# A change to a kernel

A Trainium2 kernel in raw Bass. Each change is traced through the code before it is run; then its result is given, and at the end why.

## The inputs

From the reference program:

~~~python
D_MODEL = 1024
BATCH = 1
SEQ = 512
DEPTH = 1
CHUNK = 64
Q_BLOCK = 128
D_CONV = D_MODEL // 2
CONV_WIDTH = 31
N_DIFF_HEADS = 4
DIFF_HEAD_DIM = 64
VALUE_HEAD_DIM = 2 * DIFF_HEAD_DIM
D_ATTN = N_DIFF_HEADS * VALUE_HEAD_DIM
D_IN = 2 * D_CONV + 3 * D_ATTN
REL_BUCKETS = 32
REL_MAX_DIST = 128
N_EXPERTS = 32
TOP_K = 4
D_FF = D_MODEL
SWIGLU_LIMIT = 7.0
SWIGLU_ALPHA = 1.702
MOE_BLOCK = 128
EPS = 1e-5
kernel_name = "hybrid_conv_diffattn_moe_block"
_drawn_inputs = setup_inputs
def setup_inputs(seed: int = 0) -> dict:
    key = jax.random.key(seed)
    ks = jax.random.split(key, 21)
    f32 = jnp.float32
    def nrm(k, shape, scale):
        return jax.random.normal(k, shape, f32) * scale
    return {
        "x": nrm(ks[0], (BATCH, SEQ, D_MODEL), 1.0),
        "norm_mix_g": 1.0 + nrm(ks[1], (DEPTH, D_MODEL), 0.02),
        "w_in": nrm(ks[2], (DEPTH, D_MODEL, D_IN), D_MODEL ** -0.5),
        "conv_w": nrm(ks[3], (DEPTH, CONV_WIDTH, D_CONV), CONV_WIDTH ** -0.5),
        "conv_b": nrm(ks[4], (DEPTH, D_CONV), 0.01),
        "conv_ln_g": 1.0 + nrm(ks[5], (DEPTH, D_CONV), 0.02),
        "conv_ln_b": nrm(ks[6], (DEPTH, D_CONV), 0.01),
        "q_norm_g": 1.0 + nrm(ks[7], (DEPTH, 2, DIFF_HEAD_DIM), 0.02),
        "k_norm_g": 1.0 + nrm(ks[8], (DEPTH, 2, DIFF_HEAD_DIM), 0.02),
        "lambda_qk": nrm(ks[9], (DEPTH, 4, DIFF_HEAD_DIM), 0.1),
        "subln_g": 1.0 + nrm(ks[10], (DEPTH, VALUE_HEAD_DIM), 0.02),
        "rel_bias": nrm(ks[11], (REL_BUCKETS, N_DIFF_HEADS), 0.5),
        "w_out": nrm(ks[12], (DEPTH, D_CONV + D_ATTN, D_MODEL), (D_CONV + D_ATTN) ** -0.5),
        "norm_ffn_g": 1.0 + nrm(ks[13], (DEPTH, D_MODEL), 0.02),
        "router_w": nrm(ks[14], (DEPTH, D_MODEL, N_EXPERTS), D_MODEL ** -0.5),
        "router_b": nrm(ks[15], (DEPTH, N_EXPERTS), 0.01),
        "w_gate_up": nrm(ks[16], (DEPTH, N_EXPERTS, D_MODEL, 2 * D_FF), D_MODEL ** -0.5),
        "b_gate_up": nrm(ks[17], (DEPTH, N_EXPERTS, 2 * D_FF), 0.01),
        "w_down": nrm(ks[18], (DEPTH, N_EXPERTS, D_FF, D_MODEL), D_FF ** -0.5),
        "b_down": nrm(ks[19], (DEPTH, N_EXPERTS, D_MODEL), 0.01),
    }
def setup_inputs(seed=0):
    import zlib
    import numpy as np
    out = dict(_drawn_inputs(seed))
    spreads = {}
    factors = {'conv_b': 3.393, 'conv_ln_b': 3.882, 'router_b': 3.047, 'b_gate_up': 8.0, 'b_down': 8.0}
    for name, (base, spread) in spreads.items():
        noise = np.random.default_rng([zlib.crc32(name.encode()), seed]).standard_normal(out[name].shape)
        drawn = base * np.exp(spread * noise) if base else spread * noise
        out[name] = __import__('jax').numpy.asarray(drawn.astype(out[name].dtype))
    for name, factor in factors.items():
        out[name] = (out[name] * factor).astype(out[name].dtype)
    return out
~~~

## The kernel

This version passes the check below. Parts that the changes do not touch are left out, as marked.

~~~python
import math
from contextlib import ExitStack
import concourse.bass as bass
from concourse import mybir
F32 = mybir.dt.float32
F32R = mybir.dt.float32r
I32 = mybir.dt.int32
U32 = mybir.dt.uint32
ALU = mybir.AluOpType
ACT = mybir.ActivationFunctionType
AX = mybir.AxisListType
P = 128
S, D = 512, 1024
T, KT = S // P, D // P
DC = 512
TAPS = 31
H, DH, DV = 4, 64, 128
BUCKETS, CHUNK = 32, 64
E, TOPK, FF = 32, 4, 1024
LIMIT, ALPHA = 7.0, 1.702
EPS = 1e-5
LAMBDA_INIT = 0.8 - 0.6 * math.exp(-0.3 * 0)
SCALE = DH ** -0.5
MASKED = -1e30
EXTRA = S * TOPK // P
ITEMS = E + EXTRA
PLACES = ITEMS + 4
NOWHERE = 1 << 20
REL = S + P
CW = 2048
RING, FRONT_RING, HI = 12, 6, 3
# ... lines 32 to 37 stand in the diff
    exact = half // 2
    table = np.zeros((BUCKETS, REL), np.float32)
    for i in range(REL - 1):
        rel = i - (S - 1)
# ... lines 42 to 50 left out
def build(nc, x, norm_mix_g, w_in, conv_w, conv_b, conv_ln_g, conv_ln_b, q_norm_g, k_norm_g,
# ... lines 52 to 54 left out
    with ctx:
        base = (nc.sbuf_base + 63) // 64 * 64
        def at(name, shape, dt, offset):
            return nc.alloc_sbuf_tensor_at(name, shape, dt, offset=base + offset)
        def sem(name):
            return ctx.enter_context(nc.semaphore(name))
        ring = at("ring", [P, RING, CW], F32, 0)
# ... lines 62 to 67 stand in the diff
        inv_dc = at("inv_dc", [P, P], F32, c0 + 1536)
        ones = at("ones", [P, P], F32, c0 + 2048)
        expert_of = at("expert_of", [P, P], F32, c0 + 2560)
        sel_up = at("sel_up", [P, P], F32R, c0 + 3072)
# ... lines 72 to 75 left out
        cw_sb = at("cw_sb", [P, 4, TAPS], F32, c0 + 5504)
# ... lines 77 to 80 left out
        qg, kg, sg = vecs[:, 20:21], vecs[:, 21:22], vecs[:, 22:23]
        eps, spare = vecs[:, 23:24], vecs[:, 29:30]
        lam2, rlam = vecs[:, 24:26], vecs[:, 26:28]
        stat = at("stat", [P, 48], F32, c0 + 6176)
        ss1, rstd1 = stat[:, 0:4], stat[:, 4:8]
        ss2, rstd2 = stat[:, 8:12], stat[:, 12:16]
        so, rstdo = stat[:, 16:32], stat[:, 32:48]
# ... lines 88 to 95 left out
        bias_hi = at("bias_hi", [P, H, S], F32R, up)
        bias_lo = at("bias_lo", [P, H, S], F32R, up + 8192)
        xs = at("xs", [P, T, D], F32, up + 16384)
        qT = at("qT", [P, H, S], F32, up + 16384)
        kT = at("kT", [P, H, S], F32, up + 24576)
        v_tok = at("v_tok", [P, T, DC], F32, up + 32768)
        pd = at("pd", [P, 2, S], F32, up + 40960)
        pdT = at("pdT", [P, 2, S], F32, up + 45056)
        rows_st = at("rows_st", [P, H, REL], F32, up + 32768)
        oneh = at("oneh", [BUCKETS, REL], F32, up + 43008)
        tab_b = at("tab_b", [BUCKETS, H, P], F32, up + 45568)
        tab = at("tab", [BUCKETS, H], F32, up + 47616)
        lqk = at("lqk", [P, 4, DH], F32, up + 47648)
        h1 = at("h1", [P, T, D], F32, r0)
        uT_hi = at("uT_hi", [P, KT, S], F32R, r0 + 16384)
        uT_lo = at("uT_lo", [P, KT, S], F32R, r0 + 32768)
        PAD = TAPS - 1
        u_pad = at("u_pad", [P, 4, S + PAD], F32, r0 + 49152)
        std = at("std", [P, S], F32, r0 + 49152)
        q_tok = at("q_tok", [P, T, DC], F32, r0 + 57856)
        sig_g = at("sig_g", [P, 4, S], F32, r0 + 57856)
        o_tok = at("o_tok", [P, T, DC], F32, r0 + 57856)
        acc = at("acc", [P, 4, S], F32, r0 + 66048)
        k_tok = at("k_tok", [P, T, DC], F32, r0 + 74240)
        bias_raw = at("bias_raw", [P, H, S], F32, r0 + 74240)
        prob = at("prob", [P, 2, 2, S], F32, r0 + 74240)
        ln_tmp = at("ln_tmp", [P, 4, S], F32, r0 + 24576)
        no_token = at("no_token", [P, P, 2], I32, r0 + 66048)
        junk = at("junk", [P, S], F32, r0 + 40960)
        cw_raw = at("cw_raw", [TAPS, DC], F32, r0 + 58880)
        lprod = at("lprod", [P, 2, DH], F32, r0 + 57856)
# ... lines 127 to 132 stand in the diff
        k0 = r0 + 78336
        lg = at("lg", [P, T, E], F32, k0)
        onehj = at("onehj", [P, 2, TOPK, E], F32, c0 + 3072)
# ... lines 136 to 160 left out
        psum = ctx.enter_context(nc.psum_tensor("psum", [P, 8 * 512], F32))
        def bank(i, n=1):
            return psum[:, i * 512:(i + n) * 512]
# ... lines 164 to 166 left out
        x_loaded = [sem(f"x_loaded{t}") for t in range(T)]
        slot_loaded = [sem(f"slot_loaded{s}") for s in range(RING)]
        tab_loaded, gmix_loaded, small_loaded = sem("tab_loaded"), sem("gmix_loaded"), sem("small_loaded")
        g_ffn_loaded, braw_loaded = sem("g_ffn_loaded"), sem("braw_loaded")
# ... lines 171 to 185 stand in the diff
            sem("scores_done"), sem("max_ready"), sem("exp_done"), sem("pd_ready"))
        pdT_done, pdT_evac, pv_done, o_evac, o_std, o_scaled = (
            sem("pdT_done"), sem("pdT_evac"), sem("pv_done"), sem("o_evac"), sem("o_std"), sem("o_scaled"))
        oT_done, oT_hi, mix_attn, tile_done, h1_conv = (
            sem("oT_done"), sem("oT_hi"), sem("mix_attn"), sem("tile_done"), sem("h1_conv"))
# ... lines 191 to 209 left out
        gate_ready, lin_ready, sig_ready, act_ready = (
            sem("gate_ready"), sem("lin_ready"), sem("sig_ready"), sem("act_ready"))
        aT_done, aT_hi_done, aT_ready, y_ready = (
            sem("aT_done"), sem("aT_hi_done"), sem("aT_ready"), sem("y_ready"))
        gd_ready, gdT_done, gdT_evac, bias_dn_done, bias_dn_added, bhl_pad = (
            sem("gd_ready"), sem("gdT_done"), sem("gdT_evac"), sem("bias_dn_done"), sem("bias_dn_added"),
            sem("bhl_pad"))
# ... lines 217 to 230 stand in the diff
            return (body + number // PER_ITEM + FRONT_USES[slot(number)] + 1) * 16
        def chunk(body, number):
            return body * PER_ITEM + number + N_FRONT
# ... lines 234 to 236 left out
        consts_total, small_total = [0], [0]
        block = ctx.enter_context(nc.Block())
        @block.sync
        def _(sp):
            for t in range(T):
# ... lines 242 to 262 stand in the diff
            def load_down(number, expert, j):
                src = w_down[expert, j * 2 * P:(j + 1) * 2 * P, :].rearrange("(k p) n -> p k n", p=P)
                sp.dma_start(ring[:, slot(number), :].rearrange("p (k n) -> p k n", k=2),
                             src).then_inc(slot_loaded[slot(number)], 16)
            sp.wait_ge(pv_done, len(units))
            for m in range(2 * UP + DOWN):
                if m == PER_ITEM - 3:
                    sp.wait_ge(hn_stored, 16 * T)
                if m == PER_ITEM - 1:
                    sp.wait_ge(xg_loaded, 16)
# ... lines 273 to 279 stand in the diff
                else:
                    load_down(m, 0, m - 2 * UP)
            sp.wait_ge(items_ready, 1)
            last = sp.value_load(last_item_i[0:1, 0:1], min_val=E - 1, max_val=ITEMS - 1)
# ... lines 284 to 304 left out
        def _(pool):
            n = 0
            def const(ins):
                nonlocal n
                n += 1
                ins.then_inc(consts, 1)
                pool.wait_ge(consts, n)
            const(nc.gpsimd.memset(ident[:, :], 0.0))
            const(nc.gpsimd.memset(tri[:, :], 1.0))
            const(nc.gpsimd.affine_select(out=ident[:, :], in_=ident[:, :], compare_op=ALU.not_equal,
# ... lines 315 to 321 stand in the diff
            const(nc.gpsimd.memset(no_token[:, :, 0:1], NOWHERE))
            const(nc.gpsimd.memset(no_token[:, :, 1:2], 0))
            for b in range(3):
                const(nc.gpsimd.memset(thr[b * E:(b + 1) * E], float(P * (b + 1))))
# ... lines 326 to 424 left out
            last = pool.value_load(last_item_i[0:1, 0:1], min_val=E - 1, max_val=ITEMS - 1)
# ... lines 426 to 437 left out
            pool.wait_ge(next_slots, last * 16)
            pool.sem_inc(pool_passed, 1)
        @block.scalar
        def _(act):
            act.dma_start(tab[:, :], rel_bias).then_inc(tab_loaded, 16)
# ... lines 443 to 463 stand in the diff
                act.wait_ge(xT_done, k + 1)
                nc.scalar.activation(uT_hi[:, k, :], bank(k), ACT.Copy, scale=gmix[:, k:k + 1]).then_inc(uhi_done, 1)
# ... lines 466 to 491 stand in the diff
                    act.wait_ge(qk_evac, (which * T + t) * (2 * H + 1) + 1)
                    for m in range(2 * H):
                        nc.scalar.activation(bank(first_bank + t)[:, m * DH:(m + 1) * DH], bank(first_bank + t)[:, m * DH:(m + 1) * DH],
                                             ACT.Square, accum_out=qk_ss[:, which, t * 8 + m:t * 8 + m + 1]).then_inc(qk_evac, 1)
                act.wait_ge(qk_evac, (which + 1) * T * (2 * H + 1))
                nc.scalar.activation(qk_rstd[:, which, :], qk_ss[:, which, :], ACT.Sqrt, bias=eps,
                                     scale=1.0 / DH).then_inc(qk_std, 1)
# ... lines 499 to 513 stand in the diff
                nk = (qb + 1) * P
                act.wait_ge(max_ready, i + 1)
                if i >= 2:
# ... lines 517 to 531 stand in the diff
            def deviation():
                act.wait_ge(var_done, 1)
                nc.scalar.activation(std[:, :], bank(7), ACT.Sqrt, bias=eps).then_inc(std_done, 1)
            def silu():
                act.wait_ge(normed, 1)
                for c in range(4):
                    nc.scalar.activation(ln_tmp[:, c, :], acc[:, c, :], ACT.Silu, bias=ln_b[:, c:c + 1],
# ... lines 539 to 565 stand in the diff
            act.dma_start(g_ffn[:, :], norm_ffn_g.partition_broadcast(P)).then_inc(g_ffn_loaded, 16)
            for t in range(T):
                act.wait_ge(oT_done, t + 1)
                nc.scalar.activation(uT_hi[:, 4:8, t * P:(t + 1) * P], bank(t).rearrange("p (h c) -> p h c", h=H),
                                     ACT.Copy, scale=sg).then_inc(oT_hi, 1)
# ... lines 571 to 678 left out
        def _(dve):
            steps = 0
            def link(ins):
                nonlocal steps
                steps += 1
                ins.then_inc(dve_step, 1)
                dve.wait_ge(dve_step, steps)
            TT = nc.vector.tensor_tensor
# ... lines 687 to 702 stand in the diff
                dve.wait_ge(uhi_done, k + 1)
                STT(out=uT_lo[:, k, :], in0=bank(k), scalar=gmix[:, k:k + 1], in1=uT_hi[:, k, :].bitcast(F32),
                    op0=ALU.mult, op1=ALU.subtract).then_inc(u_ready, 1)
            lo_front(1)
            dve.wait_ge(small_loaded, 16 * small_total[0])
# ... lines 708 to 734 stand in the diff
                    else:
                        dve.wait_ge(conv_dve, dve_taps.index((c, w - 1)) + 1)
                        STT(out=acc[:, c, :], in0=u_pad[:, c, w:w + S], scalar=cw_sb[:, c, w:w + 1],
                            in1=acc[:, c, :], op0=ALU.mult, op1=ALU.add).then_inc(conv_dve, 1)
                    tap += 1
            def qk_scale(which, tok):
                dve.wait_ge(qk_std, which + 1)
                link(nc.vector.reciprocal(qk_rstd[:, which, :], qk_rstd[:, which, :]))
# ... lines 743 to 790 stand in the diff
            def norm():
                dve.wait_ge(std_done, 1)
                dve.wait_ge(squared, 1)
                link(nc.vector.reciprocal(std[:, :], std[:, :]))
                TT(acc[:, :, :], acc[:, :, :], std[:, :].unsqueeze(1).to_broadcast([P, 4, S]), ALU.mult).then_inc(normed, 1)
            def conv_lo():
                dve.wait_ge(conv_hi, 1)
                TT(uT_lo[:, 0:4, :], ln_tmp[:, :, :], uT_hi[:, 0:4, :].bitcast(F32), ALU.subtract).then_inc(mix_conv, 1)
            def add_tile(j):
                n, t = j // T, j % T
                if t < T - 1:
                    dve.wait_ge(tile_done, n * (T - 1) + t + 1)
                else:
# ... lines 804 to 810 stand in the diff
                    row_max(i + 1)
# ... lines 812 to 818 stand in the diff
                add_tile(j)
            dve.wait_ge(o_std, 1)
            link(nc.vector.reciprocal(rstdo[:, :], rstdo[:, :]))
            link(TS(rstdo[:, :], rstdo[:, :], 1.0 - LAMBDA_INIT, None, ALU.mult))
# ... lines 823 to 826 left out
            for t in range(T):
                cols = slice(t * P, (t + 1) * P)
# ... lines 829 to 990 left out
            last = dve.value_load(last_item_i[0:1, 0:1], min_val=E - 1, max_val=ITEMS - 1)
# ... lines 992 to 1000 left out
        def _(pe):
            MM = nc.tensor.matmul
            def split_mm(o, s_hi, s_lo, m_hi, m_lo, first, last):
                MM(o, s_hi, m_hi, start=first, stop=False)
# ... lines 1005 to 1021 stand in the diff
                for h in range(H):
                    if which == 1:
                        pe.wait_ge(qT_evac, h + 1)
                    for t in range(T):
# ... lines 1026 to 1066 stand in the diff
                if i >= 2:
                    pe.wait_ge(exp_done, 2 * (i - 1))
                for m in range(2):
                    o = bank(2 * (i % 2) + m)[:, 0:nk]
# ... lines 1071 to 1073 left out
                    ins = MM(o, ident_r[:, :], bias_lo[:, h, S - nk:S], start=False, stop=True)
                ins.then_inc(scores_done, 1)
            pe.wait_ge(kT_evac, H)
            pe.wait_ge(v_evac, T)
# ... lines 1078 to 1085 stand in the diff
                pe.wait_ge(squared, 1)
                for c in range(4):
                    ins = MM(bank(7), inv_dc[:, :], ln_tmp[:, c, :], start=(c == 0), stop=(c == 3))
# ... lines 1089 to 1095 stand in the diff
                                   first=(kk == 0), last=(kk == 3))
                if done is not None:
                    ins.then_inc(done, 1)
            def tile_of_conv(j):
                if j == 0:
                    pe.wait_ge(mix_conv, 1)
                else:
                    pe.wait_ge(h1_conv, j)
# ... lines 1104 to 1121 stand in the diff
                ins.then_inc(pv_done, 1)
            for i in range(len(units)):
# ... lines 1124 to 1129 stand in the diff
                    tile_of_conv(i - FIRST_TILE)
                pe.wait_ge(pd_ready, i + 1)
                if i >= 2:
                    pe.wait_ge(pdT_evac, i - 1)
                for kb in range(qb + 1):
                    ins = nc.tensor.transpose(bank(4 + i % 2)[:, kb * P:(kb + 1) * P], pd[:, i % 2, kb * P:(kb + 1) * P], ident[:, :])
                ins.then_inc(pdT_done, 1)
                if i >= 1:
                    values(i - 1)
            values(len(units) - 1)
            for j in range(len(units) - FIRST_TILE, 2 * T - 1):
# ... lines 1141 to 1320 left out
~~~

## The check

Each version is built for the chip and then run in the instruction-level simulator with its race detector on. The run must end, and the outputs must be finite and agree with the reference within bounds. A version can fail by a data race, a semaphore race, a deadlock, NaN or inf, wrong values, a read of memory that it has not written, or a refusal by the build. The simulator fills memory that was never written with NaN and refuses most reads of bytes that still belong to an earlier tile.

## Change 1, to the kernel above

~~~diff
--- before.py
+++ after.py
@@ -32,6 +32,7 @@
 N_FRONT = 14
 PER_ITEM = 12
 UP, DOWN = 8, 4
+PE_TAPS = CW // P
 def bucket_onehot():
     import numpy as np
     half = BUCKETS // 2
@@ -62,6 +63,7 @@
         wlo = at("wlo", [P, RING, CW], F32R, 0)
         whi = at("whi", [P, HI, CW], F32R, RING * CW * 4)
         c0 = (RING + HI) * CW * 4
+        diag = at("diag", [P, PE_TAPS, P], F32, 5 * CW * 4)
         ident = at("ident", [P, P], F32, c0)
         ident_r = at("ident_r", [P, P], F32R, c0 + 512)
         tri = at("tri", [P, P], F32, c0 + 1024)
@@ -127,6 +129,7 @@
         qk_ss = at("qk_ss", [P, 2, 32], F32, c0 + 3072)
         qk_rstd = at("qk_rstd", [P, 2, 32], F32, c0 + 3328)
         att = at("att", [P, 2, 8], F32, c0 + 3584)
+        inv_sum = at("inv_sum", [P, T * H], F32, c0 + 3648)
         hn = at("hn", [P, T, D], F32, r0 + 49152)
         hnT = at("hnT", [P, 2, KT * P], F32, r0 + 66048)
         g_ffn = at("g_ffn", [P, D], F32, r0 + 74240)
@@ -171,15 +174,18 @@
         bias_stored, bias_loaded = sem("bias_stored"), sem("bias_loaded")
         table_filled, hn_stored = sem("table_filled"), sem("hn_stored")
         consts, cast_step, dve_step, act_step = sem("consts"), sem("cast_step"), sem("dve_step"), sem("act_step")
-        ss1_done, xs_done, xT_done, uhi_done, u_ready = (
-            sem("ss1_done"), sem("xs_done"), sem("xT_done"), sem("uhi_done"), sem("u_ready"))
+        eps_set, xs_done, xT_done, uhi_done, u_ready = (
+            sem("eps_set"), sem("xs_done"), sem("xT_done"), sem("uhi_done"), sem("u_ready"))
         tab_ready, brow_done, brow_evac, bias_masked, bhi_done, bias_split = (
             sem("tab_ready"), sem("brow_done"), sem("brow_evac"), sem("bias_masked"), sem("bhi_done"),
             sem("bias_split"))
         lam_sum, lam_exp = sem("lam_sum"), sem("lam_exp")
         hi_ready, lo_ready, chunk_used = sem("hi_ready"), sem("lo_ready"), sem("chunk_used")
-        a_evac, g_sig, conv_in, conv_dve = sem("a_evac"), sem("g_sig"), sem("conv_in"), sem("conv_dve")
+        g_sig, conv_in, conv_dve = sem("g_sig"), sem("conv_in"), sem("conv_dve")
         cw_turned, cw_ready = sem("cw_turned"), sem("cw_ready")
+        diag_ready, conv_pe, conv_sum = sem("diag_ready"), sem("conv_pe"), sem("conv_sum")
+        table_set, rstd1_root, rstd1_ready, qg_scaled, inv_ready = (
+            sem("table_set"), sem("rstd1_root"), sem("rstd1_ready"), sem("qg_scaled"), sem("inv_ready"))
         qk_evac, v_evac, qk_std, qk_scaled = sem("qk_evac"), sem("v_evac"), sem("qk_std"), sem("qk_scaled")
         qkT_done, qT_evac, kT_evac = sem("qkT_done"), sem("qT_evac"), sem("kT_evac")
         scores_done, max_ready, exp_done, pd_ready = (
@@ -217,14 +223,20 @@
         pool_passed = sem("pool_passed")
         out_stored = sem("out_stored")
         W_OUT = [(0, 0), (1, 0), (0, 1), (1, 1)]
-        dve_taps = [(c, w) for pair in ((2, 0), (3, 1)) for w in range(TAPS) for c in pair]
+        ROW_BANK, U_BANK = (3, 4, 6, 7), (0, 1, 4, 5)
+        FIRST_PE_TAP = TAPS - PE_TAPS
+        dve_taps = [(c, w) for w in range(TAPS) for c in (0, 1)]
+        dve_taps += [(2, 0), (3, 0)] + [(c, w) for w in range(1, FIRST_PE_TAP) for c in (2, 3)]
+        dve_taps += [(2, w) for w in range(FIRST_PE_TAP, TAPS)]
         DVE_TAPS = len(dve_taps)
-        MEAN, CENTRE, SQUARE, VARIANCE, DEVIATION, NORM, SILU, SPLIT, FIRST_TILE = 5, 6, 6, 7, 7, 8, 9, 10, 11
-        TAPS_BESIDE = 6
+        MEAN, CENTRE, SQUARE, VARIANCE, DEVIATION, NORM, SILU, SPLIT, FIRST_TILE = 6, 6, 6, 7, 7, 8, 8, 9, 10
+        TAPS_BESIDE = 5
+        PE_TAPS_BESIDE = (0, 4, 4, 4, 4)
         HI13 = FIRST_TILE + T
         LOGITS, RANKS = (2, 4, 5, 6), (3, 7, 2, 4)
         units = [(qb, h) for qb in range(T) for h in range(H)]
-        FRONT_USES = [sum(c % FRONT_RING == s for c in range(N_FRONT)) for s in range(RING)]
+        FRONT_SLOT = [0, 1, 2, 3, 4, 5, 0, 1, 2, 3, 4, 0, 1, 2]
+        FRONT_USES = [FRONT_SLOT.count(s) for s in range(RING)]
         def slot(number):
             return (number + FRONT_RING) % RING
         def loads(body, number):
@@ -242,21 +254,24 @@
                 sp.dma_start(h1[:, t, :], x[t * P:(t + 1) * P, :]).then_inc(x_loaded[t], 16)
             for c in range(N_FRONT):
                 if c == FRONT_RING:
-                    sp.wait_ge(brow_evac, 2 * H)
+                    sp.wait_ge(brow_evac, H + 1)
                     sp.dma_start(bias_rows.rearrange("h (p c) -> p h c", p=P), rows_st[:, :, :]).then_inc(bias_stored, 16)
                     sp.wait_ge(bias_stored, 16)
                     sp.dma_start(bias_raw[:, :, :], bias_rows[:, P - 1:P - 1 + P * (REL - 1)]
                                  .rearrange("h (p c) -> p h c", c=REL - 1)[:, :, 0:S]).then_inc(bias_loaded, 16)
                 if c >= FRONT_RING:
-                    sp.wait_ge(chunk_used, c - FRONT_RING + 1)
-                if c < 10:
+                    sp.wait_ge(chunk_used, max(b for b in range(c) if FRONT_SLOT[b] == FRONT_SLOT[c]) + 1)
+                if c < 4:
+                    first = (c % 2) * DC + (c // 2) * 256
+                    src, parts = w_in[:, first:first + 256], KT
+                elif c < 10:
                     g, kh = c // 2, c % 2
-                    src = w_in[kh * 512:(kh + 1) * 512, g * DC:(g + 1) * DC]
+                    src, parts = w_in[kh * 512:(kh + 1) * 512, g * DC:(g + 1) * DC], 4
                 else:
                     n, kh = W_OUT[c - 10]
-                    src = w_out[kh * 512:(kh + 1) * 512, n * 512:(n + 1) * 512]
-                sp.dma_start(ring[:, c % FRONT_RING, :].rearrange("p (k n) -> p k n", k=4),
-                             src.rearrange("(k p) n -> p k n", p=P)).then_inc(slot_loaded[c % FRONT_RING], 16)
+                    src, parts = w_out[kh * 512:(kh + 1) * 512, n * 512:(n + 1) * 512], 4
+                sp.dma_start(ring[:, FRONT_SLOT[c], :].rearrange("p (k n) -> p k n", k=parts),
+                             src.rearrange("(k p) n -> p k n", p=P)).then_inc(slot_loaded[FRONT_SLOT[c]], 16)
             def load_up(number, expert, k):
                 sp.dma_start(ring[:, slot(number), :], w_gate_up[expert, k * P:(k + 1) * P, :]
                              ).then_inc(slot_loaded[slot(number)], 16)
@@ -273,7 +288,7 @@
                 if m >= PER_ITEM:
                     sp.wait_ge(chunk_used, chunk(0, m) - PER_ITEM + 1)
                 elif m >= FRONT_RING:
-                    last = max(c for c in range(N_FRONT) if c % FRONT_RING == slot(m))
+                    last = max(c for c in range(N_FRONT) if FRONT_SLOT[c] == slot(m))
                     sp.wait_ge(chunk_used, last + 1)
                 if m < 2 * UP:
                     load_up(m, m // UP, m % UP)
@@ -315,7 +330,6 @@
                                           fill=1.0, base=0, pattern=[[-1, P]], channel_multiplier=1))
             const(nc.gpsimd.affine_select(out=tri[:, :], in_=tri[:, :], compare_op=ALU.is_gt,
                                           fill=0.0, base=0, pattern=[[1, P]], channel_multiplier=-1))
-            const(nc.gpsimd.memset(eps, EPS))
             const(nc.gpsimd.memset(u_pad[:, :, 0:PAD], 0.0))
             const(nc.gpsimd.memset(inv_dc[:, :], 1.0 / DC))
             const(nc.gpsimd.memset(ones[:, :], 1.0))
@@ -443,21 +457,20 @@
             act.dma_start(oneh[:, :], onehot).then_inc(tab_loaded, 16)
             with nc.allow_non_contiguous_dma(reason="a vector of 4 KB, once"):
                 act.dma_start(gmix, norm_mix_g.rearrange("(k p) -> p k", p=P)).then_inc(gmix_loaded, 16)
-            act.wait_ge(consts, consts_total[0])
+            act.wait_ge(table_set, 1)
+            nc.scalar.activation(spare, spare, ACT.Sqrt).then_inc(table_set, 1)
             for t in range(T):
                 act.wait_ge(x_loaded[t], 16)
                 nc.scalar.activation(xs[:, t, :], h1[:, t, :], ACT.Square, accum_out=ss1[:, t:t + 1]).then_inc(act_step, 1)
-            act.wait_ge(act_step, T)
-            nc.scalar.activation(rstd1[:, :], ss1[:, :], ACT.Sqrt, bias=eps, scale=1.0 / D).then_inc(ss1_done, 1)
-            for h in range(H):
-                act.wait_ge(brow_done, h + 1)
-                nc.scalar.activation(rows_st[:, h, 0:512], bank(h), ACT.Copy).then_inc(brow_evac, 1)
-                nc.scalar.activation(rows_st[:, h, 512:REL], bank(4 + h)[:, 0:REL - 512], ACT.Copy).then_inc(brow_evac, 1)
+                act.wait_ge(act_step, t + 1)
+                if t == 0:
+                    act.wait_ge(eps_set, 1)
+                nc.scalar.activation(rstd1[:, t:t + 1], ss1[:, t:t + 1], ACT.Sqrt, bias=eps, scale=1.0 / D).then_inc(rstd1_root, 1)
             def hi_front(c):
-                act.wait_ge(slot_loaded[c % FRONT_RING], 16 * (c // FRONT_RING + 1))
+                act.wait_ge(slot_loaded[FRONT_SLOT[c]], 16 * FRONT_SLOT[:c + 1].count(FRONT_SLOT[c]))
                 if c >= HI:
                     act.wait_ge(chunk_used, c - HI + 1)
-                nc.scalar.activation(whi[:, c % HI, :], ring[:, c % FRONT_RING, :], ACT.Copy).then_inc(hi_ready, 1)
+                nc.scalar.activation(whi[:, c % HI, :], ring[:, FRONT_SLOT[c], :], ACT.Copy).then_inc(hi_ready, 1)
             hi_front(0)
             act.wait_ge(gmix_loaded, 16)
             for k in range(KT):
@@ -466,26 +479,36 @@
             hi_front(1)
             hi_front(2)
             nc.scalar.activation(ident_r[:, :], ident[:, :], ACT.Copy).then_inc(cast_step, 1)
-            act.wait_ge(bias_masked, 1)
-            nc.scalar.activation(bias_hi[:, :, :], bias_raw[:, :, :], ACT.Copy).then_inc(bhi_done, 1)
+            for h in range(H):
+                act.wait_ge(brow_done, h + 1)
+                nc.scalar.activation(rows_st[:, h, 0:512], bank(ROW_BANK[h]), ACT.Copy).then_inc(brow_evac, 1)
+            nc.scalar.activation(rows_st[:, :, 512:REL], bank(5).rearrange("p (h c) -> p h c", h=H), ACT.Copy).then_inc(brow_evac, 1)
             hi_front(3)
+            def diagonals():
+                act.wait_ge(cw_ready, 1)
+                act.wait_ge(chunk_used, 6)
+                for n in range(PE_TAPS):
+                    w = FIRST_PE_TAP + n
+                    nc.scalar.activation(diag[:, n, :], ident[:, :], ACT.Copy,
+                                         scale=cw_sb[:, 3, w:w + 1]).then_inc(diag_ready, 1)
             act.wait_ge(chunk_used, 2)
-            for c in range(4):
-                nc.scalar.activation(u_pad[:, c, PAD:PAD + S], bank(c), ACT.Copy).then_inc(a_evac, 1)
+            act.wait_ge(lam_sum, 1)
+            for c in range(2):
+                nc.scalar.activation(sig_g[:, c, :], bank(2 + c), ACT.Sigmoid).then_inc(g_sig, 1)
             hi_front(4)
             hi_front(5)
             act.wait_ge(chunk_used, 4)
-            act.wait_ge(cw_turned, 1)
-            act.wait_ge(lam_sum, 1)
-            for c in range(4):
-                nc.scalar.activation(sig_g[:, c, :], bank(4 + c), ACT.Sigmoid).then_inc(g_sig, 1)
+            for c in range(2):
+                nc.scalar.activation(sig_g[:, 2 + c, :], bank(6 + c), ACT.Sigmoid).then_inc(g_sig, 1)
             hi_front(6)
+            act.wait_ge(bias_masked, 1)
+            nc.scalar.activation(bias_hi[:, :, :], bias_raw[:, :, :], ACT.Copy).then_inc(bhi_done, 1)
             hi_front(7)
             def qk_out(which, tok, first_bank, used):
                 act.wait_ge(chunk_used, used)
                 for t in range(T):
                     if which == 0 and t == 0:
-                        act.wait_ge(conv_in, 1)
+                        act.wait_ge(conv_in, 4)
                     if which == 1 and t == 0:
                         act.wait_ge(bias_split, 1)
                     nc.scalar.activation(tok[:, t, :], bank(first_bank + t), ACT.Copy).then_inc(qk_evac, 1)
@@ -499,15 +522,19 @@
             hi_front(8)
             qk_out(0, q_tok, 0, 6)
             hi_front(9)
-            hi_front(10)
             qk_out(1, k_tok, 4, 8)
-            hi_front(11)
+            diagonals()
+            act.wait_ge(qg_scaled, 1)
             for h in range(H):
                 act.wait_ge(qkT_done, h + 1)
                 nc.scalar.activation(qT[:, h, :], bank(4 + h), ACT.Copy, scale=qg).then_inc(qT_evac, 1)
             act.wait_ge(chunk_used, 10)
             for t in range(T):
                 nc.scalar.activation(v_tok[:, t, :], bank(t), ACT.Copy).then_inc(v_evac, 1)
+            for h in range(H):
+                act.wait_ge(qkT_done, H + h + 1)
+                nc.scalar.activation(kT[:, h, :], bank(4 + h), ACT.Copy, scale=kg).then_inc(kT_evac, 1)
+            act.wait_ge(lam_sum, 1)
             nc.scalar.activation(lam2[:, :], lam2[:, :], ACT.Exp).then_inc(lam_exp, 1)
             def exps(i):
                 qb, h = units[i]
@@ -517,15 +544,17 @@
                     act.wait_ge(pd_ready, i - 1)
                 for m in range(2):
                     nc.scalar.activation(prob[:, i % 2, m, 0:nk], bank(2 * (i % 2) + m)[:, 0:nk], ACT.Exp,
-                                         bias=att[:, i % 2, 2 + m:3 + m], scale=SCALE,
+                                         bias=att[:, i % 2, 2 + m:3 + m],
                                          accum_out=att[:, i % 2, 4 + m:5 + m]).then_inc(exp_done, 1)
-            def o_out(qb):
-                act.wait_ge(pv_done, H * (qb + 1))
-                nc.scalar.activation(o_tok[:, qb, :], bank(6), ACT.Copy).then_inc(o_evac, 1)
-                act.wait_ge(o_evac, qb * (H + 1) + 1)
-                for h in range(H):
-                    nc.scalar.activation(junk[:, h * DV:(h + 1) * DV], o_tok[:, qb, h * DV:(h + 1) * DV],
-                                         ACT.Square, accum_out=so[:, qb * H + h:qb * H + h + 1]).then_inc(o_evac, 1)
+            def o_out(i):
+                qb, h = units[i]
+                cols = slice(h * DV, (h + 1) * DV)
+                act.wait_ge(pv_done, i + 1)
+                act.wait_ge(inv_ready, i + 1)
+                nc.scalar.activation(o_tok[:, qb, cols], bank(6)[:, cols], ACT.Copy,
+                                     scale=inv_sum[:, i:i + 1]).then_inc(o_evac, 1)
+                nc.scalar.activation(junk[:, cols], bank(6)[:, cols], ACT.Square, scale=inv_sum[:, i:i + 1],
+                                     accum_out=so[:, i:i + 1]).then_inc(o_evac, 1)
             def square_centred():
                 act.wait_ge(centred, 1)
                 nc.scalar.activation(ln_tmp[:, :, :], acc[:, :, :], ACT.Square).then_inc(squared, 1)
@@ -539,27 +568,26 @@
                                          scale=ln_g[:, c:c + 1]).then_inc(silu_done, 1)
                 act.wait_ge(silu_done, 4)
                 nc.scalar.activation(uT_hi[:, 0:4, :], ln_tmp[:, :, :], ACT.Copy).then_inc(conv_hi, 1)
-            beside = {SQUARE: square_centred, DEVIATION: deviation, SILU: silu, HI13: lambda: hi_front(13)}
+            beside = {0: lambda: hi_front(10), 1: lambda: hi_front(11), 2: lambda: hi_front(12),
+                      SQUARE: square_centred, DEVIATION: deviation, SILU: silu, HI13: lambda: hi_front(13)}
             exps(0)
             for i in range(len(units)):
                 qb, h = units[i]
                 if i + 1 < len(units):
                     exps(i + 1)
-                if i == 1:
-                    hi_front(12)
                 act.wait_ge(pdT_done, i + 1)
                 if i >= 2:
                     act.wait_ge(pv_done, i - 1)
                 nc.scalar.activation(pdT[:, i % 2, 0:(qb + 1) * P], bank(4 + i % 2)[:, 0:(qb + 1) * P],
                                      ACT.Copy).then_inc(pdT_evac, 1)
-                if h == 0 and qb > 0:
-                    o_out(qb - 1)
+                if i > 0:
+                    o_out(i - 1)
                 if i in beside:
                     beside[i]()
             if len(units) <= HI13:
                 hi_front(13)
-            o_out(T - 1)
-            act.wait_ge(o_evac, T * (H + 1))
+            o_out(len(units) - 1)
+            act.wait_ge(o_evac, 2 * len(units))
             nc.scalar.activation(rstdo[:, :], so[:, :], ACT.Sqrt, bias=eps, scale=1.0 / DV).then_inc(o_std, 1)
             act.wait_ge(mix_conv, 1)
             act.wait_ge(pd_ready, len(units))
@@ -687,16 +715,18 @@
             TS = nc.vector.tensor_scalar
             STT = nc.vector.scalar_tensor_tensor
             COPY = nc.vector.tensor_copy
+            nc.vector.memset(spare, 1.0).then_inc(table_set, 1)
+            nc.vector.memset(eps, EPS).then_inc(eps_set, 1)
+            for t in range(T):
+                dve.wait_ge(rstd1_root, t + 1)
+                link(nc.vector.reciprocal(rstd1[:, t:t + 1], rstd1[:, t:t + 1]))
+                TS(xs[:, t, :], h1[:, t, :], rstd1[:, t:t + 1], None, ALU.mult).then_inc(xs_done, 1)
             dve.wait_ge(tab_loaded, 32)
             for h in range(H):
-                TS(tab_b[:, h, :], tab[:, h:h + 1].to_broadcast([BUCKETS, P]), 1.0 / SCALE, None, ALU.mult).then_inc(tab_ready, 1)
-            dve.wait_ge(ss1_done, 1)
-            link(nc.vector.reciprocal(rstd1[:, :], rstd1[:, :]))
-            for t in range(T):
-                TS(xs[:, t, :], h1[:, t, :], rstd1[:, t:t + 1], None, ALU.mult).then_inc(xs_done, 1)
+                COPY(tab_b[:, h, :], tab[:, h:h + 1].to_broadcast([BUCKETS, P])).then_inc(tab_ready, 1)
             def lo_front(c):
                 dve.wait_ge(hi_ready, c + 1)
-                TT(wlo[:, c % FRONT_RING, :], ring[:, c % FRONT_RING, :], whi[:, c % HI, :].bitcast(F32),
+                TT(wlo[:, FRONT_SLOT[c], :], ring[:, FRONT_SLOT[c], :], whi[:, c % HI, :].bitcast(F32),
                    ALU.subtract).then_inc(lo_ready, 1)
             lo_front(0)
             for k in range(KT):
@@ -708,27 +738,26 @@
             lq = lqk[:, :, :].rearrange("p (a b) d -> p a b d", b=2)
             link(TT(lprod[:, :, :], lq[:, :, 0, :], lq[:, :, 1, :], ALU.mult))
             nc.vector.tensor_reduce(out=lam2[:, :], in_=lprod[:, :, :], axis=AX.X, op=ALU.add).then_inc(lam_sum, 1)
+            lo_front(2)
             dve.wait_ge(cw_turned, 1)
-            COPY(cw_sb[:, :, :], bank(4)[:, 0:4 * 32].rearrange("p (c w) -> p c w", c=4)[:, :, 0:TAPS]).then_inc(cw_ready, 1)
-            dve.wait_ge(bias_loaded, 16)
-            nc.vector.memset(bias_raw[0:CHUNK, :, S - CHUNK:S], MASKED / SCALE).then_inc(bias_masked, 1)
-            lo_front(2)
-            dve.wait_ge(bhi_done, 1)
-            TT(bias_lo[:, :, :], bias_raw[:, :, :], bias_hi[:, :, :].bitcast(F32), ALU.subtract).then_inc(bias_split, 1)
+            COPY(cw_sb[:, :, :], bank(2)[:, 0:4 * 32].rearrange("p (c w) -> p c w", c=4)[:, :, 0:TAPS]).then_inc(cw_ready, 1)
+            TS(qg, qg, SCALE, None, ALU.mult).then_inc(qg_scaled, 1)
             lo_front(3)
-            lo_front(4)
-            lo_front(5)
-            dve.wait_ge(g_sig, 4)
-            dve.wait_ge(a_evac, 4)
-            TT(u_pad[:, :, PAD:], u_pad[:, :, PAD:], sig_g[:, :, :], ALU.mult).then_inc(conv_in, 1)
+            def gated(c):
+                dve.wait_ge(g_sig, c + 1)
+                TT(u_pad[:, c, PAD:], bank(U_BANK[c]), sig_g[:, c, :], ALU.mult).then_inc(conv_in, 1)
+            def split_bias():
+                dve.wait_ge(bhi_done, 1)
+                TT(bias_lo[:, :, :], bias_raw[:, :, :], bias_hi[:, :, :].bitcast(F32), ALU.subtract).then_inc(bias_split, 1)
             tap = 0
             def conv(count):
                 nonlocal tap
                 for c, w in dve_taps[tap:tap + count]:
                     if tap == 0:
-                        dve.wait_ge(conv_in, 1)
                         dve.wait_ge(cw_ready, 1)
                         dve.wait_ge(table_filled, 16)
+                    if w == 0:
+                        dve.wait_ge(conv_in, c + 1)
                     if w == 0:
                         TS(acc[:, c, :], u_pad[:, c, 0:S], cw_sb[:, c, 0:1], cb[:, c:c + 1], ALU.mult,
                            ALU.add).then_inc(conv_dve, 1)
@@ -743,48 +772,56 @@
                 v = tok[:, :, :].rearrange("p t (m d) -> p (t m) d", d=DH)
                 TT(v, v, qk_rstd[:, which, :].unsqueeze(2).to_broadcast([P, T * 2 * H, DH]),
                    ALU.mult).then_inc(qk_scaled, 1)
+            gated(0)
+            gated(1)
+            conv(4)
+            lo_front(4)
+            conv(18)
+            dve.wait_ge(bias_loaded, 16)
+            nc.vector.memset(bias_raw[0:CHUNK, :, S - CHUNK:S], MASKED).then_inc(bias_masked, 1)
+            gated(2)
+            gated(3)
+            lo_front(5)
+            conv(6)
             lo_front(6)
-            conv(20)
+            conv(10)
+            split_bias()
             lo_front(7)
             conv(20)
             lo_front(8)
-            conv(18)
+            conv(6)
             qk_scale(0, q_tok)
             lo_front(9)
-            conv(18)
-            lo_front(10)
-            conv(16)
+            conv(12)
             qk_scale(1, k_tok)
-            lo_front(11)
-            for h in range(H):
-                dve.wait_ge(qkT_done, H + h + 1)
-                TS(kT[:, h, :], bank(4 + h), kg, None, ALU.mult).then_inc(kT_evac, 1)
+            conv(2)
             dve.wait_ge(lam_exp, 1)
-            link(nc.vector.memset(rlam[:, 0:1], 1.0))
             link(TT(rlam[:, 1:2], lam2[:, 1:2], lam2[:, 0:1], ALU.subtract))
             link(TS(rlam[:, 1:2], rlam[:, 1:2], LAMBDA_INIT, None, ALU.subtract))
             def row_max(i):
                 qb, h = units[i]
                 nk = (qb + 1) * P
                 dve.wait_ge(scores_done, i + 1)
-                link(nc.vector.tensor_reduce(
-                    out=att[:, i % 2, 0:2],
+                nc.vector.tensor_reduce(
+                    out=att[:, i % 2, 2:4],
                     in_=bank(2 * (i % 2), 2).rearrange("p (m k) -> p m k", m=2)[:, :, 0:nk],
-                    axis=AX.X, op=ALU.max))
-                TS(att[:, i % 2, 2:4], att[:, i % 2, 0:2], -SCALE, None, ALU.mult).then_inc(max_ready, 1)
+                    axis=AX.X, op=ALU.max, negate=True).then_inc(max_ready, 1)
             def difference(i):
                 qb, h = units[i]
                 nk = (qb + 1) * P
                 dve.wait_ge(exp_done, 2 * i + 2)
-                link(nc.vector.reciprocal(att[:, i % 2, 6:8], att[:, i % 2, 4:6]))
-                link(TT(att[:, i % 2, 6:8], att[:, i % 2, 6:8], rlam[:, :], ALU.mult))
+                link(nc.vector.reciprocal(att[:, i % 2, 6:7], att[:, i % 2, 5:6]))
+                link(TS(att[:, i % 2, 7:8], att[:, i % 2, 4:5], att[:, i % 2, 6:7], rlam[:, 1:2], ALU.mult, ALU.mult))
                 if i == 0:
                     dve.wait_ge(bias_stored, 16)
                 if i >= 2:
                     dve.wait_ge(pdT_done, i - 1)
-                link(TS(pd[:, i % 2, 0:nk], prob[:, i % 2, 1, 0:nk], att[:, i % 2, 7:8], None, ALU.mult))
-                STT(out=pd[:, i % 2, 0:nk], in0=prob[:, i % 2, 0, 0:nk], scalar=att[:, i % 2, 6:7],
-                    in1=pd[:, i % 2, 0:nk], op0=ALU.mult, op1=ALU.add).then_inc(pd_ready, 1)
+                STT(out=pd[:, i % 2, 0:nk], in0=prob[:, i % 2, 1, 0:nk], scalar=att[:, i % 2, 7:8],
+                    in1=prob[:, i % 2, 0, 0:nk], op0=ALU.mult, op1=ALU.add).then_inc(pd_ready, 1)
+                nc.vector.reciprocal(inv_sum[:, i:i + 1], att[:, i % 2, 4:5]).then_inc(inv_ready, 1)
+            def add_pe_taps():
+                dve.wait_ge(conv_pe, 1)
+                TT(acc[:, 3, :], bank(7), acc[:, 3, :], ALU.add).then_inc(conv_sum, 1)
             def centre():
                 dve.wait_ge(mean_done, 1)
                 TT(acc[:, :, :], acc[:, :, :], bank(7).unsqueeze(1).to_broadcast([P, 4, S]), ALU.subtract).then_inc(centred, 1)
@@ -804,7 +841,11 @@
                     dve.wait_ge(chunk_used, 10 + n + 1)
                 cols = slice(n * 512, (n + 1) * 512)
                 TT(h1[:, t, cols], bank(7), h1[:, t, cols], ALU.add).then_inc(h1_conv, 1)
-            beside = {CENTRE: centre, NORM: norm, SPLIT: conv_lo, 13: lambda: lo_front(12)}
+            def conv_end():
+                conv(DVE_TAPS)
+                add_pe_taps()
+            beside = {MEAN - 1: conv_end, CENTRE: centre, CENTRE + 1: lambda: lo_front(10), NORM: norm, SPLIT: conv_lo,
+                      SPLIT + 1: lambda: lo_front(11), 13: lambda: lo_front(12)}
             row_max(0)
             for i in range(len(units)):
                 if i + 1 < len(units):
@@ -812,7 +853,8 @@
                 if i > FIRST_TILE:
                     add_tile(i - FIRST_TILE - 1)
                 difference(i)
-                conv(TAPS_BESIDE if i < MEAN else DVE_TAPS)
+                if i < MEAN - 1:
+                    conv(TAPS_BESIDE)
                 if i in beside:
                     beside[i]()
             for j in range(len(units) - FIRST_TILE - 1, 2 * T - 2):
@@ -1005,17 +1047,15 @@
                 MM(o, s_lo, m_hi, start=False, stop=False)
                 return MM(o, s_hi, m_lo, start=False, stop=last)
             pe.wait_ge(consts, consts_total[0])
-            pe.wait_ge(tab_ready, H)
-            for h in range(H):
-                MM(bank(h), tab_b[:, h, :], oneh[:, 0:512], start=True, stop=True)
-                MM(bank(4 + h)[:, 0:REL - 512], tab_b[:, h, :], oneh[:, 512:REL], start=True, stop=True).then_inc(brow_done, 1)
-            for k in range(KT):
-                if k == 0:
-                    pe.wait_ge(brow_evac, 2 * H)
-                    pe.wait_ge(xs_done, T)
-                for t in range(T):
+            for t in range(T):
+                pe.wait_ge(xs_done, t + 1)
+                for k in range(KT):
                     ins = nc.tensor.transpose(bank(k)[:, t * P:(t + 1) * P], xs[:, t, k * P:(k + 1) * P], ident[:, :])
-                ins.then_inc(xT_done, 1)
+                    if t == T - 1:
+                        ins.then_inc(xT_done, 1)
+            def bias_row(h):
+                MM(bank(ROW_BANK[h]), tab_b[:, h, :], oneh[:, 0:512], start=True, stop=True)
+                MM(bank(5)[:, h * P:(h + 1) * P], tab_b[:, h, :], oneh[:, 512:REL], start=True, stop=True).then_inc(brow_done, 1)
             def turn_qk(which, tok):
                 pe.wait_ge(qk_scaled, which + 1)
                 pe.wait_ge(qk_evac, 2 * T * (2 * H + 1))
@@ -1026,41 +1066,64 @@
                         ins = nc.tensor.transpose(bank(4 + h)[:, t * P:(t + 1) * P],
                                                   tok[:, t, h * 2 * DH:(h + 1) * 2 * DH], ident[:, :])
                     ins.then_inc(qkT_done, 1)
-            for c in range(10):
+            for c in range(4):
+                pe.wait_ge(lo_ready, c + 1)
+                if c == 1:
+                    pe.wait_ge(cw_ready, 1)
+                if c == 2:
+                    pe.wait_ge(brow_evac, H + 1)
+                W_hi, W_lo = whi[:, c % HI, :], wlo[:, FRONT_SLOT[c], :]
+                for o in range(2):
+                    if c == 1 and o == 1:
+                        pe.wait_ge(brow_evac, 1)
+                    for k in range(KT):
+                        if c == 0 and o == 0:
+                            pe.wait_ge(u_ready, k + 1)
+                        wc = slice(k * 256 + o * P, k * 256 + (o + 1) * P)
+                        ins = split_mm(bank(2 * c + o), W_hi[:, wc], W_lo[:, wc], uT_hi[:, k, :], uT_lo[:, k, :],
+                                       first=(k == 0), last=(k == KT - 1))
+                ins.then_inc(chunk_used, 1)
+                if c == 0:
+                    pe.wait_ge(small_loaded, 16 * small_total[0])
+                    for o in range(4):
+                        ins = nc.tensor.transpose(bank(2)[:, o * 32:o * 32 + TAPS], cw_raw[:, o * P:(o + 1) * P],
+                                                  ident[0:TAPS, 0:TAPS])
+                    ins.then_inc(cw_turned, 1)
+                    pe.wait_ge(tab_ready, H)
+                    for h in range(H):
+                        bias_row(h)
+            for c in range(4, 10):
                 g, kh, first_bank = c // 2, c % 2, 4 * (c // 2 % 2)
                 pe.wait_ge(lo_ready, c + 1)
-                if c < 2:
-                    pe.wait_ge(u_ready, 4 + 4 * c)
-                if c == 2:
-                    pe.wait_ge(cw_ready, 1)
                 if c == 4:
-                    pe.wait_ge(a_evac, 4)
+                    pe.wait_ge(conv_in, 2)
                 if c == 6:
-                    pe.wait_ge(g_sig, 4)
+                    pe.wait_ge(conv_in, 4)
                 if c == 8:
                     pe.wait_ge(qk_evac, T * (2 * H + 1))
-                W_hi, W_lo = whi[:, c % HI, :], wlo[:, c % FRONT_RING, :]
+                W_hi, W_lo = whi[:, c % HI, :], wlo[:, FRONT_SLOT[c], :]
                 for o in range(4):
                     for kk in range(4):
                         k, cols = 4 * kh + kk, slice(o * P, (o + 1) * P)
                         wk = slice(kk * 512, (kk + 1) * 512)
-                        ends = dict(first=(k == 0), last=(k == KT - 1))
-                        if g < 2:
-                            wc = slice(kk * 512 + o * P, kk * 512 + (o + 1) * P)
-                            ins = split_mm(bank(first_bank + o), W_hi[:, wc], W_lo[:, wc], uT_hi[:, k, :], uT_lo[:, k, :], **ends)
-                        else:
-                            ins = split_mm(bank(first_bank + o), uT_hi[:, k, cols], uT_lo[:, k, cols], W_hi[:, wk], W_lo[:, wk], **ends)
+                        ins = split_mm(bank(first_bank + o), uT_hi[:, k, cols], uT_lo[:, k, cols], W_hi[:, wk], W_lo[:, wk],
+                                       first=(k == 0), last=(k == KT - 1))
                     if c == 9 and o == 2:
                         turn_qk(0, q_tok)
                 ins.then_inc(chunk_used, 1)
-                if c == 0:
-                    pe.wait_ge(u_ready, KT)
-                    pe.wait_ge(small_loaded, 16 * small_total[0])
-                    for o in range(4):
-                        ins = nc.tensor.transpose(bank(4)[:, o * 32:o * 32 + TAPS], cw_raw[:, o * P:(o + 1) * P],
-                                                  ident[0:TAPS, 0:TAPS])
-                    ins.then_inc(cw_turned, 1)
             turn_qk(1, k_tok)
+            tap = 0
+            def conv_taps(count):
+                nonlocal tap
+                for n in range(tap, tap + count):
+                    w = FIRST_PE_TAP + n
+                    if n == 0:
+                        pe.wait_ge(conv_in, 4)
+                    pe.wait_ge(diag_ready, n + 1)
+                    ins = MM(bank(7), diag[:, n, :], u_pad[:, 3, w:w + S], start=(n == 0), stop=(n == PE_TAPS - 1))
+                tap += count
+                if count and tap == PE_TAPS:
+                    ins.then_inc(conv_pe, 1)
             def scores(i):
                 qb, h = units[i]
                 nk = (qb + 1) * P
@@ -1078,8 +1141,11 @@
             pe.wait_ge(bias_split, 1)
             pe.wait_ge(cast_step, 1)
             def mean_part(c):
-                pe.wait_ge(conv_dve, dve_taps.index((c, TAPS - 1)) + 1)
-                ins = MM(bank(7), inv_dc[:, :], acc[:, c, :], start=(c == 2), stop=(c == 1))
+                if c == 3:
+                    pe.wait_ge(conv_sum, 1)
+                else:
+                    pe.wait_ge(conv_dve, dve_taps.index((c, TAPS - 1)) + 1)
+                ins = MM(bank(7), inv_dc[:, :], acc[:, c, :], start=(c == 3), stop=(c == 1))
                 if c == 1:
                     ins.then_inc(mean_done, 1)
             def variance():
@@ -1089,7 +1155,7 @@
                 ins.then_inc(var_done, 1)
             def half_rows(o, c, t, done):
                 n, kh = W_OUT[c - 10]
-                W_hi, W_lo = whi[:, c % HI, :], wlo[:, c % FRONT_RING, :]
+                W_hi, W_lo = whi[:, c % HI, :], wlo[:, FRONT_SLOT[c], :]
                 for kk in range(4):
                     k, cols, wk = 4 * kh + kk, slice(t * P, (t + 1) * P), slice(kk * 512, (kk + 1) * 512)
                     ins = split_mm(o, uT_hi[:, k, cols], uT_lo[:, k, cols], W_hi[:, wk], W_lo[:, wk],
@@ -1104,18 +1170,17 @@
                 c = 10 + j // T
                 pe.wait_ge(lo_ready, c + 1)
                 half_rows(bank(7), c, j % T, tile_done if j % T < T - 1 else chunk_used)
-            def last_means():
-                mean_part(3)
-                mean_part(1)
-            beside = {MEAN - 2: lambda: mean_part(2), MEAN - 1: lambda: mean_part(0), MEAN: last_means,
-                      VARIANCE: variance}
+            def means():
+                for c in (3, 2, 0, 1):
+                    mean_part(c)
+            beside = {MEAN: means, VARIANCE: variance}
             scores(0)
             scores(1)
             def values(i):
                 qb, h = units[i]
                 pe.wait_ge(pdT_evac, i + 1)
                 if h == 0 and qb >= 1:
-                    pe.wait_ge(o_evac, (qb - 1) * (H + 1) + 1)
+                    pe.wait_ge(o_evac, 2 * H * qb)
                 for kb in range(qb + 1):
                     ins = MM(bank(6)[:, h * DV:(h + 1) * DV], pdT[:, i % 2, kb * P:(kb + 1) * P],
                              v_tok[:, kb, h * DV:(h + 1) * DV], start=(kb == 0), stop=(kb == qb))
@@ -1124,6 +1189,8 @@
                 qb, h = units[i]
                 if i + 2 < len(units):
                     scores(i + 2)
+                if i < len(PE_TAPS_BESIDE):
+                    conv_taps(PE_TAPS_BESIDE[i])
                 if i in beside:
                     beside[i]()
                 if FIRST_TILE <= i < FIRST_TILE + 2 * T:
~~~

### Trace

1. Hunks in order.
- `PE_TAPS` = 2048/128 = 16.
- `diag` on ring slot 5; `inv_sum` at c0+3648.
- Semaphores added or dropped (`ss1_done`, `a_evac` go).
- New tap list, stage numbers and `FRONT_SLOT`.
- SP: new slots, and chunks 0-3 as 256-column pieces.
- Pool: the `eps` memset leaves.
- ACT: per-tile rstd1, bias rows from banks 3, 4, 6, 7, 5, two sigmoid pairs, `diagonals`, kT moved here, per-head `o_out` from bank 6.
- DVE: `gated`, `split_bias`, regrouped taps, negated max, new `difference`, `add_pe_taps`.
- PE: transposes by t, chunks 0-3, 16 taps in bank 7, one `means`, a new `values` wait.

2. Slots. `FRONT_SLOT` gives counts 3, 3, 3, 2, 2, 1, which sum to 14 = `N_FRONT`. Chunk 6 reuses slot 0 after `chunk_used` 1, chunk 10 slot 4 after 5, chunk 13 slot 2 after 9. ACT waits `16 * FRONT_SLOT[:c + 1].count(...)`: 32 for c=10, 48 for c=11. These agree.

3. Can `diag` be overwritten or written early? It is 16·128·4 = 8192 B, exactly slot 5. Its only front chunk is 5, and `act.wait_ge(chunk_used, 6)` precedes the writes. The next load there is m=11, behind `sp.wait_ge(pv_done, len(units))`, long after the taps. Closed.

4. Start-up. `eps` and `spare` are written by DVE; ACT waits `table_set` 1 and `eps_set` 1. ACT lost its `consts` wait but reads `ident` only after `xT_done`, which PE raises after its own `consts` wait. Per t, ACT waits `act_step` t+1, DVE waits `rstd1_root` t+1 and links the reciprocal, and PE waits `xs_done` t+1. That chain is complete.

5. Banks in chunks 0-3. Chunk 0 at k=0 overwrites bank 0 after `u_ready` 1, when both readers of bank 0 have finished; bank 1 follows `u_ready` 8. The taps' transpose uses bank 2, read before `cw_ready`, for which chunk 1 waits. Bank 3 waits `brow_evac` 1; banks 4 to 7 wait 5. Bank 5 is read only after all four `brow_done`. Chunk 4 waits `conv_in` 2 (banks 0-3 drained), chunk 6 waits 4. Columns: c=1 starts at 512, c=2 at 256, c=3 at 768, which matches `U_BANK` and the sigmoid banks.

6. ACT's old `cw_turned` wait is gone, and `sig_g` lies over `cw_raw` (58880 to 60928). ACT waits `chunk_used` 2, and PE reached chunk 1 only through `cw_ready`. `lprod` is covered by `lam_sum`. `v_tok` over `rows_st` follows `bias_masked`, hence the store. `k_tok` over `bias_raw` waits `bias_split`.

7. Taps. 62 + 2 + 28 + 16 = 108 on DVE, channel 3 taking w 0..14; PE takes 15..30. DVE does 78 before the units, 4·0 + 5·5 = 25 in i=0..4, and the last 5 in `conv_end` at i=5. PE does 0+4+4+4+4 = 16 and raises `conv_pe` at i=4. Bank 7 is free because PE waited `kT_evac` H. `add_pe_taps` needs tap (3,14), number 92; tap (2,16) waits for 93. Good.

8. Stage deadlock? PE i=6 waits `conv_sum` from DVE i=5, which needs scores(6), issued at PE i=4. Centre at DVE 6 needs `means`, placed before PE's `pd_ready` 7 wait. The variance, deviation, norm, silu and split chain at 7, 7, 8, 8, 9 feeds tile 0 at 10, with `lo_front(10)` at DVE 7. No cycle is visible.

9. Arithmetic. SCALE moves into qg, and ACT waits `qg_scaled`; the table and mask lose 1/SCALE. `negate=True` supplies −max. p0 + p1·(−λ·s0/s1), times `inv_sum` = 1/s0, is the old value; `so` uses the same scale. `rlam[:, 0:1]` has no printed reader left.

10. The new reciprocal reads `att[:, i % 2, 4:5]` after the instruction that raises `pd_ready`, while exps(i+2) rewrites that word. exps(i+2) also waits `max_ready` i+3, raised by row_max(i+2), a later DVE instruction. The Trainium skill gives VectorE as a strict FIFO, whose next op starts after the pipe empties. A narrow margin, but ordered by that. `inv_sum` begins where `att` ends (3648); later users of those bytes are left out, though DVE waits `o_std` before the routing.

11. Bank 6. The removed `o_out(qb)` read the bank once per row of heads, and the next row's first `values` waited for that copy; the squares were read from `o_tok`. Now both activations read `bank(6)[:, cols]` for one head, while PE writes the next head's columns of the same bank. Does anything make values(i+1) wait for o_out(i)?
- ACT iteration i+1 issues exps(i+2), then the copy that brings `pdT_evac` to i+2, then o_out(i).
- values(i+1) waits `pdT_evac` i+2, reached before o_out(i).
- PE's earlier waits are `pd_ready` i+3 and `exp_done` 2(i+3), both resting on exps(i+2), also before o_out(i), plus `pdT_evac` i+1.
- `o_evac` is waited on only `if h == 0 and qb >= 1`.

With i=0: o_out(0) reads columns 0-127 after `pv_done` 1. values(1) writes columns 128-255 once `pdT_evac` is 2 and `pd_ready` 3, and its h is 1, so no `o_evac` wait applies. i=5 against 6 is the same. At i=3 against 4, `o_evac` 8 closes it.

12. Bytes are disjoint, but all 128 partitions of one bank are involved. The Trainium skill's PSUM page says a TensorE write and a ScalarE read of one bank and quadrant collide even at disjoint columns, and must be guarded by bank. The pair is therefore unordered where order is required. Actual overlap depends on how fast DVE finishes difference(i+2) while ACT is still in o_out(i).

13. Forecast. Slots, aliases, tap counts and values close. The remaining fault is the unordered PE write beside ACT's per-head read of bank 6, met first at i=0 against 1. It would be reported as a bank conflict; if only overlapping bytes count, the version would pass. The bank rule is expected to decide.

Verdict before the run: it fails with a data race (chance of passing: 45 in 100).

### Result

The version failed with a data race.

~~~text
PsumBankConflict: PSUM bank conflict (core 0): PE WRITE(psum) and the earlier Activation READ(psum) both use PSUM bank 6, partitions 0-31, and nothing orders them: the earlier instruction is Activation instruction #155 and engine PE is only synchronized with Activation instructions through #153.
Prior Instruction I-882 : ACT Activation out=[dt.float32@junk_100_set:[[512, 128], [1, 128]], dt.float32@stat_66_set+16:[[48, 128], [1, 1]]] in=[dt.float32@psum_set+3072:[[4096, 128], [1, 128]], 0, dt.float32@inv_sum_106_set:[[16, 128], [1, 1]], 0] func=ActivationFunctionType.Square  update:S[o_evac]++1
Current Instruction I-2996 :  PE Matmult wait:S[pdT_evac]>=2 out=[dt.float32@psum_set+3200:[[4096, 128], [1, 128]]] in=[dt.float32@v_tok_78_set+128:[[2048, 128], [1, 128]], dt.float32@pdT_80_set+512:[[1024, 128], [1, 128]]] start_tensor_calc=True stop_tensor_calc=True tile_size=(128, 128) tile_position=(0, 0)  update:S[pv_done]++1
~~~

## Trying a fix

Step 11 found this: `psum_set+3072` is head 0 of bank 6, read by o_out(0)'s Square, Activation #155; `psum_set+3200` is values(1), whose `pdT_evac` 2 orders PE only through #153. Each `values(i)` after the first must wait for both reads by `o_out(i - 1)`.

~~~diff
--- before.py
+++ after.py
@@ -1180,6 +1180,6 @@
                 qb, h = units[i]
                 pe.wait_ge(pdT_evac, i + 1)
-                if h == 0 and qb >= 1:
-                    pe.wait_ge(o_evac, 2 * H * qb)
+                if i >= 1:
+                    pe.wait_ge(o_evac, 2 * i)
                 for kb in range(qb + 1):
                     ins = MM(bank(6)[:, h * DV:(h + 1) * DV], pdT[:, i % 2, kb * P:(kb + 1) * P],
~~~

Each `o_out` adds 2 to `o_evac`, so 2 * i covers every read through `o_out(i - 1)`. ACT issues it right after the copy that `values(i)` already awaits; it needs only `pv_done` i and `inv_ready` i, both raised before that point, so no cycle arises. The old wait for a new row is included. The remaining risk is a fault that the early stop hid, such as left-out users of the `inv_sum` bytes. Chance of passing: 88 in 100.

The patched version passed the check.

The run confirms that `pe.wait_ge(o_evac, 2 * i)` satisfies the bank check and brings no deadlock; on a chip the patched version was not run. The patch cures the fault and leaves the rest of the change in place. It gives up the overlap of `values(i)` with the Copy and Square of `o_out(i - 1)`, which the one bank forbids. The remark on left-out users of the `inv_sum` bytes was a guess; no fault showed there. The words "both raised before that point" do not hold for `pv_done` i: PE issues `values(i - 1)` after the transposes that ACT's copy awaits, so ACT may have to wait for it in `o_out(i - 1)`. There is still no cycle, because `values(i - 1)` comes before `values(i)` on PE and does not depend on it.

## Why change 1 failed

The deciding rule is that two engines' accesses to one bank and the same partitions must be ordered, disjoint columns included; it is the checker's, and the PSUM page agrees. Before the change, the bank was read only after a whole row's products, by one Copy for which the next row waited.

By that page a chip would be harmed if the two overlap in time: `PSUM_COLLISION` and wrong data read. Whether this timing overlaps was not run.

The trace in hindsight. The forecast was right. Step 11 decided it, predicting exactly `values(1)` against `o_out(0)`. It is false in "i=5 against 6 is the same": `values(6)` is issued in PE iteration 7, after `variance` waits for `squared`, and ACT raises `squared` in its iteration 6 after `o_out(5)`, so that one pair is ordered.

Step 10 is false in "whose next op starts after the pipe empties": the VectorE page adds that a next op that is not held starts earlier, and that the DRAIN is no data-visibility fence. The patched version keeps that reciprocal and passed the check, and it was not run on a chip.

Step 13's doubt, "if only overlapping bytes count", is settled: the bank counts. Slots (3, 3, 3, 2, 2, 1), DVE taps (78 + 25 + 5 = 108) and 16 PE taps recount.

To carry over. When a PSUM evacuation is split into parts, check that every matmul that writes the same bank and 32-partition quadrant is ordered with each part's read, disjoint columns included. A semaphore raised by an earlier ACT instruction does not cover the reads ACT issues after it.
